# A change to a kernel

A Trainium2 kernel in raw Bass. Each change is traced through the code before it is run; then its result is given, and at the end why.

## The inputs

From the reference program:

~~~python
D_MODEL = 1024
BATCH = 1
SEQ = 256
DEPTH = 1
DEC_BATCH = 1
DEC_SEQ = 2048
PAST_LEN = 128
MIX_POOL = D_MODEL // 4
MIX_LRU = D_MODEL // 2
MIX_CONV = D_MODEL // 4
MIX_WIDTH = MIX_POOL + MIX_LRU + MIX_CONV
IN_COLS = MIX_POOL + 2 * MIX_LRU + 2 * MIX_CONV
POOL_WINDOWS = (2, 4, 8, 16)
POOL_GROUPS = len(POOL_WINDOWS)
POOL_GROUP_WIDTH = MIX_POOL // POOL_GROUPS
LRU_HEADS = 8
LRU_HEAD_DIM = MIX_LRU // LRU_HEADS
LRU_CONV_WIDTH = 4
RG_C = 8.0
CONV_WIDTH = 31
CONV_GROUPS = 4
N_EXPERTS = 16
CAPACITY_FACTOR = 2
D_FF_EXPERT = 11 * D_MODEL // 8
RMS_EPS = 1e-6
GN_EPS = 1e-5
kernel_name = 'hybrid_pool_rglru_conformer_ec_encoder'
~~~

The reference program's inputs, by name, type and shape:

~~~text
x_prompt: float32 [1, 256, 1024]
x_sample: float32 [1, 2048, 1024]
norm1_g: float32 [1, 1024]
w_in: float32 [1, 1024, 1792]
pool_w: float32 [1, 4, 64, 64]
pool_scale: float32 [1, 256]
lru_conv_w: float32 [1, 4, 512]
lru_conv_b: float32 [1, 512]
lru_wa: float32 [1, 2, 8, 64, 64]
lru_ba: float32 [1, 2, 512]
lru_wx: float32 [1, 2, 8, 64, 64]
lru_bx: float32 [1, 2, 512]
lru_lambda: float32 [1, 2, 512]
conv_dw_w: float32 [1, 31, 256]
conv_dw_b: float32 [1, 256]
conv_gn_g: float32 [1, 256]
conv_gn_b: float32 [1, 256]
conv_pw_w: float32 [1, 256, 256]
conv_pw_b: float32 [1, 256]
w_out: float32 [1, 1024, 1024]
norm2_g: float32 [1, 1024]
router_w: float32 [1, 1024, 16]
exp_w_gate: float32 [1, 16, 1024, 1408]
exp_w_up: float32 [1, 16, 1024, 1408]
exp_w_down: float32 [1, 16, 1408, 1024]
final_g: float32 [1024]
~~~

## The kernel

This version passes the check below. Parts that the changes do not touch are left out, as marked.

~~~python
from contextlib import ExitStack
import concourse.bass as bass
from concourse import mybir
F32 = mybir.dt.float32
F32R = mybir.dt.float32r
BF16 = mybir.dt.bfloat16
I32 = mybir.dt.int32
ALU = mybir.AluOpType
ACT = mybir.ActivationFunctionType
AX = mybir.AxisListType
P = 128
D = 1024
KD = D // P
SAMPLE, PROMPT = 2048, 256
T = SAMPLE + PROMPT
NT = T // P
ST = SAMPLE // P
PTL = PROMPT // P
E = 16
FF = 11 * D // 8
KF = FF // P
CAP_S = 2 * SAMPLE // E
CAP_P = 2 * PROMPT // E
SLOTS = CAP_S + CAP_P
# ... lines 25 to 28 left out
ROW = PAD + SAMPLE + PAD + PROMPT + PAD
LO, HI = PAD, ROW - PAD
# ... lines 31 to 38 stand in the diff
C_N = C_CAP + 2 * E
V_DW = 0
# ... lines 41 to 46 left out
L_CW, L_CB, L_BA, L_BX, L_LAM, L_N = 0, 4, 5, 7, 9, 11
V_N = V_LRU + NLRU * L_N
RAW, SPLIT = 6, 5
# ... lines 50 to 56 stand in the diff
        return
    eng.wait_ge(sem, value)
def apart(eng, passed):
    eng.sem_inc(passed, 1)
# ... lines 61 to 63 left out
    def done(self, ins):
        ins.then_inc(self.sem, 1)
        self.n += 1
    def wait(self):
        self.eng.wait_ge(self.sem, self.base + self.n)
    def link(self, ins):
        self.done(ins)
        self.wait()
    def enter(self, i, per):
        self.start = self.base + self.n
        self.base, self.n, self.per = self.start + i * per, 0, per
    def leave(self, count):
        assert self.n == self.per, (self.n, self.per)
        self.base, self.n = self.start + count * self.per, 0
def encoder_layer(nc, x, consts, vecs, norm1_g, w_in, pool_w, lru_wa, lru_wx, conv_pw_w, w_out,
                  norm2_g, router_w, w_gate, w_up, w_down, final_g, y):
    ctx = ExitStack()
    with ctx:
        sem_of = lambda name: ctx.enter_context(nc.semaphore(name))
        base = -(-nc.sbuf_base // 64) * 64
        limit = nc.sbuf_usable_end
        class Region:
            def __init__(self, at):
                self.at = at
            def take(self, name, shape, dt):
                size = 2 if dt == BF16 else 4
                for n in shape[1:]:
                    size *= n
                t = nc.alloc_sbuf_tensor_at(name, shape, dt, offset=self.at)
                self.at = -(-(self.at + size) // 32) * 32
                assert self.at <= limit, (name, self.at, limit)
                return t
        keep = Region(base)
        cst = keep.take("cst", [P, C_N], F32)
        vec = keep.take("vec", [P, V_N], F32)
        tri_bf = keep.take("tri_bf", [P, P], BF16)
        ones_bf = keep.take("ones_bf", [P, P], BF16)
        iota_bf = keep.take("iota_bf", [P, CAP_S], BF16)
        gain_a = keep.take("gain_a", [P, D], F32)
        router = keep.take("router", [P, KD, E], F32)
# ... lines 104 to 113 left out
        gate_cur = keep.take("gate_cur", [P, 3], F32)
        list_sb = keep.take("list_sb", [P, 3, 8], F32)
# ... lines 116 to 121 stand in the diff
        pw_sb = lower.take("pw_sb", [P, 2, 256], F32)
        rows_at = lower.at
        rows = lower.take("rows", [P, 12, ROW], F32)
        n1 = Region(rows_at)
        n1_x = n1.take("n1_x", [P, 4, D], F32)
# ... lines 127 to 142 stand in the diff
        chosen = late.take("chosen", [P, NT, E], BF16)
        pos_e = late.take("pos_e", [P, NT], F32)
# ... lines 145 to 161 stand in the diff
        x_h = s5.take("x_h", [P, KD, SLOTS], F32R)
        x_l = s5.take("x_l", [P, KD, SLOTS], F32R)
        h_h = s5.take("h_h", [P, KF, SLOTS], F32R)
        h_l = s5.take("h_l", [P, KF, SLOTS], F32R)
        gathered = s5.take("gathered", [P, 3, D], F32)
        y_rows_sb = s5.take("y_rows_sb", [P, 3, D], F32)
        yT = s5.take("yT", [P, 2, SLOTS], F32)
# ... lines 169 to 175 stand in the diff
        fin_y = s6.take("fin_y", [P, 2, D], F32)
        fin_sq = s6.take("fin_sq", [P, D], F32)
        ps = ctx.enter_context(nc.psum_tensor("ps", [P, 8, 512], F32))
        mixed = nc.dram_tensor("mixed", [D, T], F32, kind="Internal").ap()
        resid = nc.dram_tensor("resid", [T, D], F32, kind="Internal").ap()
        tokens = nc.dram_tensor("tokens", [T, D], F32, kind="Internal").ap()
        ident = cst[:, C_IDENT:C_IDENT + P]
        mean_w = cst[:, C_MEAN:C_MEAN + P]
        cst_ld = sem_of("cst_ld")
        passed = sem_of("passed")
        gain_a_ld, gain_b_ld = sem_of("gain_a_ld"), sem_of("gain_b_ld")
# ... lines 187 to 193 left out
        sp_ready, sp_set, bf_set = sem_of("sp_ready"), sem_of("sp_set"), sem_of("bf_set")
# ... lines 195 to 199 left out
        mean_full, centred, gn_norm, gn_sil, gn_out = (sem_of(n) for n in
            ("mean_full", "centred", "gn_norm", "gn_sil", "gn_out"))
# ... lines 202 to 213 left out
        mi_hi, mi_lo, out_full, resid_r, s3_sd, s3_hr, s3_tr, s3_eva, s3_evd, rt_full, logit_r = (
            sem_of(n) for n in ("mi_hi", "mi_lo", "out_full", "resid_r", "s3_sd", "s3_hr", "s3_tr",
                                "s3_eva", "s3_evd", "rt_full", "logit_r"))
# ... lines 217 to 223 stand in the diff
        sig_done, rel, hh_done, hl_done = (sem_of(n) for n in ("sig_done", "rel", "hh_done", "hl_done"))
        oh_ready, list_mm, list_ready, list_moved = (sem_of(n) for n in
            ("oh_ready", "list_mm", "list_ready", "list_moved"))
        x_got, x_tr, xh_done, xl_done = (sem_of(n) for n in ("x_got", "x_tr", "xh_done", "xl_done"))
        y_tr, y_out, added = sem_of("y_tr"), sem_of("y_out"), sem_of("added")
        fx_ld = [sem_of(f"fx_ld{p}") for p in range(4)]
        f_sd, f_y = sem_of("f_sd"), sem_of("f_y")
        f_st = [sem_of(f"f_st{p}") for p in range(2)]
        (G_A0, G_G0, G_A1, G_G1, G_P0, G_P1, G_U, G_VAR0, G_GT, G_VAR1, G_PM0, G_PM1, G_PW0, G_PW1,
# ... lines 233 to 241 left out
        W_USED0 = SPLIT
        REL0 = PER_REL = KF + KD
        HH0 = 2
        YTR0 = 2
        YOUT0 = 2
        def over_tiles(e, body, step=None, per=0):
            for t in range(2):
                body(t, t, 0)
            with e.Fori(0, NT // 2 - 2) as i:
                if step:
                    step.enter(i, per)
                for p in range(2):
                    body(2 * i + 2 + p, p, i + 1)
                if step:
                    step.leave(NT // 2 - 2)
            for t in range(NT - 2, NT):
                body(t, t % 2, t // 2)
        def ring_tiles(e, body, step=None, per=0):
# ... lines 260 to 270 left out
        def _(sp_eng):
# ... lines 272 to 339 left out
            store_row(6, 2 + NLRU - 1, 4)
# ... lines 341 to 348 stand in the diff
                apart(e, passed)
                e.dma_start(mix_in[:, p, :, :], mix_v[:, :, bass.ds(t * P, P)]).then_inc(mi_ld[p], 16)
# ... lines 351 to 360 stand in the diff
            def chunk_src(ex, n):
                if n < 2 * KF:
                    w = (w_gate, w_up)[n % 2][bass.ds(ex, 1), :, (n // 2) * P:(n // 2 + 1) * P]
                    return w.rearrange("a (k p) n -> p (a k) n", p=P)
                w = w_down[bass.ds(ex, 1), :, (n - 2 * KF) * P:(n - 2 * KF + 1) * P]
                return w.rearrange("a (k p) n -> p (a k) n", p=P)
            def chunk_load(ex, n):
                k = KD if n < 2 * KF else KF
# ... lines 369 to 384 stand in the diff
                    e.wait_ge(lo_done, CHUNKS * ex + n + 1)
                    apart(e, passed)
                    m = n + RAW
                    chunk_load(ex + m // CHUNKS, m % CHUNKS)
            for n in range(CHUNKS - RAW):
                e.wait_ge(lo_done, CHUNKS * (E - 1) + n + 1)
# ... lines 391 to 418 left out
        def _(pool):
# ... lines 420 to 456 left out
            with e.Fori(0, NLRU) as l:
                e.wait_ge(ge_arg, l + 1)
                e.tensor_tensor(rows[:, 6, mid], rows[:, 6, mid], rows[:, 8, mid], ALU.mult).then_inc(ge_out, 1)
                for d in range(2):
                    e.wait_ge(seg_out, NS * (G_LOOP + PER_L * l + 2 * d + 2))
                    it = rows[:, 1 + 3 * d, mid]
                    e.tensor_tensor(it, it, rows[:, 9, mid], ALU.mult).then_inc(lru_i, 1)
                e.wait_ge(ge_sig, l + 1)
                e.tensor_tensor(rows[:, 8, mid], rows[:, 8, mid], rows[:, 6, mid], ALU.mult).then_inc(ge_out, 1)
            def gather(nx):
                e.wait_ge(list_ready, nx + 1)
                if not (isinstance(nx, int) and nx == 0):
                    e.wait_ge(x_tr, KD * nx)
                apart(e, passed)
                for b in range(3):
                    n = P if b < 2 else CAP_P
                    e.indirect_dma_start(gathered[0:n, b, :], None, tokens,
                                         bass.IndirectOffsetOnAxis(ap=idx_next[0:n, b:b + 1], axis=0)
                                         ).then_inc(x_got, 16)
                e.wait_ge(x_got, 48 * nx + 48)
            def pool_expert(ex, last):
# ... lines 478 to 498 left out
        def _(act):
# ... lines 500 to 625 left out
            def mix_hi(t, p, k):
                e.wait_ge(mi_ld[p], 16 * k + 16)
                wait(e, out_full, 2 * (t - 1))
                e.activation(mix_h[:, p, :, :], mix_in[:, p, :, :], ACT.Copy).then_inc(mi_hi, 1)
            def s3_evac(t, p):
                e.wait_ge(s3_tr, t + 1)
                wait(e, rt_full, t - 1)
                e.activation(s3_hT[:, p, 0:4, :], ps[:, 4, :].rearrange("p (k n) -> p k n", n=P),
                             ACT.Identity).then_inc(s3_eva, 1)
            def s3_tile(t, p, k):
                if not (isinstance(t, int) and t == NT - 1):
                    mix_hi(t + 1, 1 - p, k + p)
                if not (isinstance(t, int) and t == 0):
                    s3_evac(t - 1, 1 - p)
                e.wait_ge(resid_r, 2 * t + 2)
                rms(s3_r[:, p, :], s3_x[:, p, :], 1, p, s3_sd)
            mix_hi(0, 0, 0)
            over_tiles(e, s3_tile, step, 2)
            s3_evac(NT - 1, 1)
            e.wait_ge(sm_max, 1)
            e.activation(aff[:], aff[:], ACT.Exp).then_inc(sm_exp, 1)
            def high(ex, m):
                e.wait_ge(raw_ld[m % RAW], 16 * (PER_SLOT * ex + m // RAW + 1))
                e.wait_ge(w_used, CHUNKS * ex + m + 1)
                k = KD if m % CHUNKS < 2 * KF else KF
                e.activation(w_h[:, m % SPLIT, 0:k * P], raw[:, m % RAW, 0:k * P], ACT.Copy
                             ).then_inc(hi_done, 1)
            def x_high(nx, k):
                e.wait_ge(x_tr, KD * nx + k + 1)
                e.activation(x_h[:, k, :], ps[:, 4, 0:SLOTS], ACT.Copy).then_inc(xh_done, 1)
            def scaled_rows(ex, half):
                e.wait_ge(y_tr, YTR0 + KD * ex + 4 * half + 4)
                for b in range(3):
                    n = P if b < 2 else CAP_P
                    ins = e.activation(y_rows_sb[0:n, b, 512 * half:512 * half + 512], ps[0:n, 5 + b, :],
                                       ACT.Copy, scale=gate_cur[0:n, b:b + 1])
                ins.then_inc(y_out, 1)
            def act_expert(ex, last):
                for n in range(CHUNKS):
                    if not (last and n + AHEAD >= CHUNKS):
                        high(ex, n + AHEAD)
                    if n < 2 * KF and n % 2 == 0:
                        j = n // 2
                        e.wait_ge(w_used, W_USED0 + CHUNKS * ex + n + 1)
                        e.wait_ge(rel, REL0 + PER_REL * ex + j - 1)
                        e.activation(sig[:, j % 2, :], ps[:, 2 * (j % 2), 0:SLOTS], ACT.Sigmoid
                                     ).then_inc(sig_done, 1)
                    if 2 <= n <= 2 * KF and n % 2 == 0:
                        j = n // 2 - 1
                        e.wait_ge(rel, REL0 + PER_REL * ex + j + 1)
                        e.activation(h_h[:, j, :], hid[:, j % 2, :], ACT.Copy).then_inc(hh_done, 1)
                    if n >= 2 * KF and not last:
                        x_high(ex + 1, n - 2 * KF)
                    if n == 2 * KF + 4:
                        e.wait_ge(list_moved, 2 * ex + 2)
                        scaled_rows(ex, 0)
                scaled_rows(ex, 1)
# ... lines 683 to 695 left out
        def _(pe):
# ... lines 697 to 723 left out
            def z_tile(g, n_tile, between=()):
                slot = n_tile % 2 if isinstance(n_tile, int) else n_tile[1]
                for s, (t0, c0, n) in enumerate(SEG):
                    wait(e, seg_out, NS * (g - 1) + s + 1)
                    for k in range(KD):
                        ins = e.matmul(ps[:, s, 0:n], w_ring[:, slot, k, :], normT[:, k, t0:t0 + n],
                                       start=k == 0, stop=k == KD - 1)
                    ins.then_inc(seg_full, 1)
                    for at, work in between:
                        if at == s:
                            work()
# ... lines 735 to 746 stand in the diff
                    wait(e, seg_out, NS * ((G_VAR0, G_VAR1)[i] - 1) + s + 1)
                    e.wait_ge(squared, NS * i + s + 1)
                    e.matmul(ps[:, s, 0:n], mean_w, rows[:, (0, 3)[i], c0:c0 + n],
# ... lines 750 to 760 stand in the diff
                e.wait_ge(pooled, i + 1)
                segments(G_PM0 + i, lambda s, t0, c0, n: [(bd_pool[:, i, :], rows[:, 10 + i, c0:c0 + n])])
# ... lines 763 to 815 left out
            e.wait_ge(gain_b_ld, 32)
# ... lines 817 to 832 stand in the diff
                for first, end in ((0, ST), (ST, NT)):
                    for t in range(first, end - 1):
                        n = end - 1 - t
                        ins = e.matmul(ps[:, 6, (t + 1) * E:end * E].rearrange("p (t e) -> p t e", e=E),
# ... lines 837 to 844 left out
            def slot_list(nx):
# ... lines 846 to 849 left out
                for b in range(3):
                    n = P if b < 2 else CAP_P
                    tiles = range(ST) if b < 2 else range(ST, NT)
                    for t in tiles:
                        c = b * P if b < 2 else 0
                        ins = e.matmul(ps[0:n, 4, 8 * b:8 * b + 5], onehot[:, t, c:c + n], moving[:, t, :],
                                       start=t == tiles[0], stop=t == tiles[-1])
                ins.then_inc(list_mm, 1)
            def x_turn(nx, k):
                if k == 0:
                    e.wait_ge(list_ready, nx + 1)
                    e.wait_ge(x_got, 48 * nx + 48)
                else:
                    e.wait_ge(xl_done, KD * nx + k)
                for b in range(3):
                    n = P if b < 2 else CAP_P
                    ins = e.transpose(ps[:, 4, b * P:b * P + n], gathered[0:n, b, k * P:(k + 1) * P],
                                      cst[0:n, C_IDENT:C_IDENT + n])
                ins.then_inc(x_tr, 1)
            def y_turn(ex, dd):
                e.wait_ge(rel, REL0 + PER_REL * ex + KF + dd + 1)
                if dd % 4 == 0:
                    e.wait_ge(y_out, YOUT0 + 2 * ex + dd // 4)
                for b in range(3):
                    n = P if b < 2 else CAP_P
                    ins = e.transpose(ps[0:n, 5 + b, (dd % 4) * P:(dd % 4 + 1) * P],
                                      yT[:, dd % 2, b * P:b * P + n], ident)
                ins.then_inc(y_tr, 1)
            def pe_expert(ex, last):
                for n in range(CHUNKS):
                    e.wait_ge(lo_done, CHUNKS * ex + n + 1)
# ... lines 881 to 883 left out
                    if n < 2 * KF:
                        j = n // 2
                        bank = 2 * (j % 2) + n % 2
                        if n == 0:
                            e.wait_ge(xl_done, KD * ex + KD)
                        if n % 2 == 0:
                            e.wait_ge(rel, REL0 + PER_REL * ex + (j - 1 if j >= 2 else 2 * j - 2))
                        m = 0
                        for k in range(KD):
                            for lhs, rhs in ((wl, x_h), (wh, x_l), (wh, x_h)):
                                m += 1
                                ins = e.matmul(ps[:, bank, 0:SLOTS], lhs(k), rhs[:, k, :],
# ... lines 896 to 906 stand in the diff
                        for k in range(KF):
                            if dd == 0 and k == KF - 1:
                                e.wait_ge(hl_done, KF * ex + KF)
# ... lines 910 to 928 left out
        def _(dve):
# ... lines 930 to 946 left out
            def n1_tile(t, q, k):
                p = q % 2
                e.wait_ge(n1_sd, t + 1)
                normed(n1_h[:, p, :], n1_x[:, q, :], gain_a, 0, q,
                       lambda: wait(e, n1_tr, t - 1)).then_inc(n1_hr, 1)
                if not (isinstance(t, int) and t == 0):
                    n1_evac(t - 1, 1 - p)
            ring_tiles(e, n1_tile, step, 4)
            n1_evac(NT - 1, 1)
            e.tensor_copy(tri_bf[:], cst[:, C_TRI:C_TRI + P]).then_inc(bf_set, 1)
            e.tensor_copy(ones_bf[:], cst[:, C_ONES:C_ONES + P]).then_inc(bf_set, 1)
            e.tensor_copy(iota_bf[:], cst[:, C_IOTA:C_IOTA + CAP_S]).then_inc(bf_set, 1)
            e.tensor_copy(moving[:, :, 0:2], cst[:, C_ID:C_ID + 2 * NT].rearrange("p (t c) -> p t c", c=2)
                          ).then_inc(bf_set, 1)
            e.memset(list_sb[:], 0.0).then_inc(bf_set, 1)
# ... lines 962 to 975 left out
            step.link(e.scalar_tensor_tensor(out=S(7), in0=S(4), scalar=2.0, in1=S(7),
                                             op0=ALU.mult, op1=ALU.add))
            e.tensor_scalar(S(5), S(7), 4.0, None, ALU.mult).then_inc(sp_set, 1)
# ... lines 979 to 990 stand in the diff
                e.tensor_tensor(rows[:, v, mid], rows[:, v, mid], rows[:, 1, mid], ALU.mult).then_inc(glu, 1)
# ... lines 992 to 995 left out
                for k in range(1, 31):
                    ins = e.scalar_tensor_tensor(out=rows[:, c, mid], in0=rows[:, v, LO - 15 + k:HI - 15 + k],
                                                 scalar=tap(k), in1=rows[:, c, mid],
                                                 op0=ALU.mult, op1=ALU.add)
                    if k < 30:
                        step.link(ins)
# ... lines 1002 to 1009 stand in the diff
                step.link(e.tensor_scalar(c, u[:, LO - 2:HI - 2], at(L_CW), at(L_CB), ALU.mult, ALU.add))
                for k in range(1, 4):
                    ins = e.scalar_tensor_tensor(out=c, in0=u[:, LO - 2 + k:HI - 2 + k], scalar=at(L_CW + k),
# ... lines 1013 to 1017 left out
            def gn_mult(i):
                e.wait_ge(gn_norm, i + 1)
                e.wait_ge(centred, NS * (i + 1))
                e.tensor_tensor(rows[:, C[i], mid], rows[:, C[i], mid], rows[:, V[i], mid], ALU.mult
                                ).then_inc(gn_sil, 1)
            def gn_silu(i):
                e.wait_ge(gn_aff, i + 1)
# ... lines 1025 to 1031 stand in the diff
            e.wait_ge(seg_out, NS * (G_U + 1))
            e.wait_ge(pooled, 2)
# ... lines 1034 to 1093 left out
            def s3_tile(t, p, k):
# ... lines 1095 to 1099 left out
                for h in range(2):
# ... lines 1101 to 1103 left out
                                    ).then_inc(resid_r, 1)
                    if h == 0 and not first:
                        s3_evac(t - 1, 1 - p)
                e.wait_ge(s3_sd, t + 1)
                def free():
                    wait(e, tok_st[p], 16 * k)
                    wait(e, s3_tr, t - 1)
                normed(s3_h[:, p, :], s3_r[:, p, :], gain_b, 1, p, free).then_inc(s3_hr, 1)
                if not first:
                    s3_logits(t - 1)
            e.wait_ge(gain_b_ld, 32)
# ... lines 1115 to 1119 left out
            spread = lambda ap, n: ap.unsqueeze(2).to_broadcast([P, NT, n])
            step.link(e.tensor_reduce(smax[:, 0, :], aff[:], AX.X, ALU.max))
            e.tensor_tensor(aff[:], aff[:], spread(smax[:, 0, :], E), ALU.subtract).then_inc(sm_max, 1)
# ... lines 1123 to 1154 stand in the diff
            e.wait_ge(rk_out, 1)
# ... lines 1156 to 1185 left out
            def read_list(nx):
                e.wait_ge(list_mm, nx + 1)
                wait(e, list_moved, 2 * nx)
# ... lines 1189 to 1191 left out
                step.done(e.tensor_tensor(list_tmp[:], list_sb[:, :, 2], list_sb[:, :, 3], ALU.add))
                step.link(e.scalar_tensor_tensor(out=idx_next[:], in0=list_sb[:, :, 0], scalar=float(P),
                                                 in1=list_sb[:, :, 1], op0=ALU.mult, op1=ALU.add))
                e.tensor_tensor(gate_next[:], list_tmp[:], list_sb[:, :, 4], ALU.add).then_inc(list_ready, 1)
            def x_low(nx, k):
                e.wait_ge(xh_done, KD * nx + k + 1)
                e.tensor_tensor(x_l[:, k, :], ps[:, 4, 0:SLOTS], x_h[:, k, :].bitcast(F32), ALU.subtract
                                ).then_inc(xl_done, 1)
            def dve_expert(ex, last):
                for n in range(CHUNKS):
                    if not (last and n + AHEAD >= CHUNKS):
                        low(ex, n + AHEAD)
                    if 2 <= n <= 2 * KF and n % 2 == 0:
                        j = n // 2 - 1
                        e.wait_ge(hh_done, HH0 + KF * ex + j + 1)
                        e.tensor_tensor(h_l[:, j, :], hid[:, j % 2, :], h_h[:, j, :].bitcast(F32),
                                        ALU.subtract).then_inc(hl_done, 1)
                    if n < 2 * KF and n % 2 == 1:
# ... lines 1210 to 1214 left out
                        e.wait_ge(hh_done, HH0 + KF * ex + j - 1)
                        e.tensor_tensor(hid[:, j % 2, :], u, sig[:, j % 2, :], ALU.mult).then_inc(rel, 1)
                    if n == 8 and not last:
                        one_hots(ex + 1)
                    if n == 14 and not last:
                        read_list(ex + 1)
                    if n >= 2 * KF:
# ... lines 1222 to 1228 stand in the diff
                e.wait_ge(tok_st[p], 16 * NT // 2)
# ... lines 1230 to 1248 left out
def shape_constants(np):
    c = np.zeros((P, C_N), np.float32)
    p = np.arange(P)
    c[:, C_IDENT:C_IDENT + P] = np.eye(P)
# ... lines 1253 to 1258 stand in the diff
    ids[:, :, 1] = p[:, None]
# ... lines 1260 to 1303 left out
~~~

## The check

Each version is built for the chip and then run in the instruction-level simulator with its race detector on. The run must end, and the outputs must be finite and agree with the reference within bounds. A version can fail by a data race, a semaphore race, a deadlock, NaN or inf, wrong values, a read of memory that it has not written, or a refusal by the build. The simulator fills memory that was never written with NaN and refuses most reads of bytes that still belong to an earlier tile. The race detector takes semaphore waits and drains, with what follows from them, as order. Queue order serves between TensorE's matmuls and transposes, except in the row-tile case below; on another engine it does not order a compute instruction's write after an earlier compute instruction's read, whatever the distance. It also counts as data races, when nothing orders them, two engines on one PSUM bank and 32-partition quadrant, reads included; two matmuls from different row tiles of one tiling mode into one bank and quadrant; and two Pool instructions in which different Q7 cores both read or both write the same 16 partitions, the cores being counted from each operand's start partition. A wait on an engine's compute instruction covers its earlier compute instructions. Most reads of SBUF or PSUM bytes last written under another tensor's name are refused, padding included.

## Change 1, to the kernel above

~~~diff
--- before.py
+++ after.py
@@ -31,8 +31,8 @@
 SEQ = [(PAD, SAMPLE), (PAD + SAMPLE + PAD, PROMPT)]
 SEG = [(512 * s, PAD + 512 * s, 512) for s in range(SAMPLE // 512)] + [(SAMPLE, SEQ[1][0], PROMPT)]
 NS = len(SEG)
-C_IDENT, C_MEAN, C_TRI, C_ONES, C_IOTA = 0, 128, 256, 384, 512
-C_ID = 768
+C_IDENT, C_MEAN, C_TRI, C_ONES, C_SAME, C_IOTA = 0, 128, 256, 384, 512, 640
+C_ID = 896
 C_EDGE = C_ID + 2 * NT
 C_INVW = C_EDGE + 32
 C_CAP = C_INVW + 2
@@ -50,7 +50,7 @@
 AHEAD = SPLIT - 1
 CHUNKS = 2 * KF + KD
 PER_SLOT = CHUNKS // RAW
-LATE = 4 * D + 4 * (3 * NT * E + 5 * 2 * E + 3 * NT) + 2 * 6 * NT * E + 512
+LATE = 4 * (3 * NT * E + 2 * 2 * E + 3 * NT + 6 * P) + 2 * (6 * NT * E + 3 * P) + 768
 GELU_K = 1.5957691216057308
 def wait(eng, sem, value):
     if isinstance(value, int) and value <= 0:
@@ -116,6 +116,7 @@
         list_tmp = keep.take("list_tmp", [P, 3], F32)
         lower = Region(keep.at)
         normT = lower.take("normT", [P, KD, T], F32)
+        w_ring_at = lower.at
         w_ring = lower.take("w_ring", [P, 2, KD, P], F32)
         bd_w = lower.take("bd_w", [P, 4, P], F32)
         bd_pool = lower.take("bd_pool", [P, 2, P], F32)
@@ -127,16 +128,22 @@
         n1_h = n1.take("n1_h", [P, 2, D], F32)
         n1_sq = n1.take("n1_sq", [P, D], F32)
         late = Region(limit - LATE)
-        gain_b = late.take("gain_b", [P, D], F32)
         aff = late.take("aff", [P, NT, E], F32)
         slot_of = late.take("slot_of", [P, NT, E], F32)
         gate_parts = late.take("gate_parts", [P, NT, E, 3], BF16)
         gate_f = late.take("gate_f", [P, NT, E], F32)
         smax = late.take("smax", [P, 2, NT], F32)
-        thr = late.take("thr", [P, 2 * E], I32)
-        cand = late.take("cand", [P, 2 * E], I32)
-        bit = late.take("bit", [P, 2 * E], I32)
-        hit = late.take("hit", [P, 2 * E], I32)
+        aff_t = late.take("aff_t", [P, 3, P], F32)
+        over_t = late.take("over_t", [P, 3, P], BF16)
+        same_e = late.take("same_e", [P, P], F32R)
+        found = late.take("found", [P, 2], F32R)
+        cand = late.take("cand", [P, 2, 2], I32)
+        next_bit = late.take("next_bit", [P, 2], I32)
+        two_bits = late.take("two_bits", [P, 2], I32)
+        with_bit = late.take("with_bit", [P, 2], I32)
+        hit = late.take("hit", [P, 2], I32)
+        thr_row = late.take("thr_row", [E, 2, P], F32)
+        thr = late.take("thr", [P, 2 * E], F32)
         need = late.take("need", [P, 2 * E], F32)
         over = late.take("over", [P, NT, E], BF16)
         same = late.take("same", [P, NT, E], BF16)
@@ -145,17 +152,19 @@
         s3 = Region(keep.at)
         wo_h = s3.take("wo_h", [P, KD, D], F32R)
         wo_l = s3.take("wo_l", [P, KD, D], F32R)
+        s3_hT = s3.take("s3_hT", [P, 2, KD, P], F32)
         assert s3.at <= keep.at + KD * T * 4
-        s3 = Region(rows_at)
+        s3 = Region(w_ring_at)
         mix_in = s3.take("mix_in", [P, 2, KD, P], F32)
         mix_h = s3.take("mix_h", [P, 2, KD, P], F32R)
         mix_l = s3.take("mix_l", [P, 2, KD, P], F32R)
         s3_x = s3.take("s3_x", [P, 2, D], F32)
         s3_r = s3.take("s3_r", [P, 2, D], F32)
         s3_h = s3.take("s3_h", [P, 2, D], F32)
-        s3_hT = s3.take("s3_hT", [P, 2, KD, P], F32)
-        raw = s3.take("raw", [P, RAW, KF * P], F32)
-        assert s3.at <= limit - LATE
+        gain_b = s3.take("gain_b", [P, D], F32)
+        raw_at = limit - LATE - RAW * KF * P * 4
+        assert s3.at <= raw_at, (s3.at, raw_at)
+        raw = Region(raw_at).take("raw", [P, RAW, KF * P], F32)
         s5 = Region(keep.at)
         w_h = s5.take("w_h", [P, SPLIT, KF * P], F32R)
         w_l = s5.take("w_l", [P, SPLIT, KF * P], F32R)
@@ -169,7 +178,6 @@
         sig = s5.take("sig", [P, 2, SLOTS], F32)
         hid = s5.take("hid", [P, 2, SLOTS], F32)
         onehot = s5.take("onehot", [P, NT, CAP_S], BF16)
-        raw_at = rows_at + 4 * (2 * KD * P * 3 + 2 * D * 3 + 2 * KD * P)
         assert s5.at <= raw_at, (s5.at, raw_at)
         s6 = Region(keep.at)
         fin_x = s6.take("fin_x", [P, 4, D], F32)
@@ -217,7 +225,8 @@
         resid_st = [sem_of(f"resid_st{p}") for p in range(2)]
         tok_st = [sem_of(f"tok_st{p}") for p in range(2)]
         sm_max, sm_exp = sem_of("sm_max"), sem_of("sm_exp")
-        th_ge, th_cnt = sem_of("th_ge"), sem_of("th_cnt")
+        aff_ready, aff_turned = sem_of("aff_ready"), sem_of("aff_turned")
+        th_ge, th_cnt, thr_ready, thr_wide = (sem_of(n) for n in ("th_ge", "th_cnt", "thr_ready", "thr_wide"))
         rk_in, rk_out = sem_of("rk_in"), sem_of("rk_out")
         raw_ld = [sem_of(f"raw_ld{r}") for r in range(RAW)]
         hi_done, lo_done, w_used = sem_of("hi_done"), sem_of("lo_done"), sem_of("w_used")
@@ -341,8 +350,6 @@
             for s in range(4):
                 e.wait_ge(mix_st[s], 32)
             e.wait_ge(mix_st[4], 32 * NLRU)
-            e.dma_start(gain_b[:], norm2_g.partition_broadcast(P)).then_inc(gain_b_ld, 16)
-            e.dma_start(router[:], router_w.rearrange("(k p) n -> p k n", p=P)).then_inc(gain_b_ld, 16)
             mix_v = mixed.rearrange("(k p) t -> p k t", p=P)
             def s3_load(t, p):
                 wait(e, mi_lo, t - 1)
@@ -351,10 +358,11 @@
                 wait(e, s3_sd, t - 1)
                 apart(e, passed)
                 e.dma_start(s3_x[:, p, :], x_rows(t)).then_inc(s3x_ld[p], 16)
-            def s3_store(t, p):
+            def resid_store(t, p):
                 e.wait_ge(resid_r, 2 * t + 2)
                 apart(e, passed)
                 e.dma_start(resid[bass.ds(t * P, P), :], s3_r[:, p, :]).then_inc(resid_st[p], 16)
+            def tokens_store(t, p):
                 e.wait_ge(s3_hr, t + 1)
                 apart(e, passed)
                 e.dma_start(tokens[bass.ds(t * P, P), :], s3_h[:, p, :]).then_inc(tok_st[p], 16)
@@ -369,16 +377,20 @@
                 e.dma_start(raw[:, n % RAW, 0:k * P].rearrange("p (k n) -> p k n", k=k),
                             chunk_src(ex, n)).then_inc(raw_ld[n % RAW], 16)
             e.wait_ge(wo_lo, KD)
+            e.dma_start(gain_b[:], norm2_g.partition_broadcast(P)).then_inc(gain_b_ld, 16)
+            e.dma_start(router[:], router_w.rearrange("(k p) n -> p k n", p=P)).then_inc(gain_b_ld, 16)
             s3_load(0, 0)
             s3_load(1, 1)
             for n in range(RAW):
                 chunk_load(0, n)
             with e.Fori(0, NT // 2 - 1) as i:
                 for p in range(2):
-                    s3_store(2 * i + p, p)
+                    resid_store(2 * i + p, p)
                     s3_load(2 * i + p + 2, p)
-            s3_store(NT - 2, 0)
-            s3_store(NT - 1, 1)
+                    tokens_store(2 * i + p, p)
+            for t in (NT - 2, NT - 1):
+                resid_store(t, t % 2)
+                tokens_store(t, t % 2)
             e.dma_start(gain_a[:], final_g.partition_broadcast(P)).then_inc(gain_a_ld, 16)
             with e.Fori(0, E - 1) as ex:
                 for n in range(CHUNKS):
@@ -735,12 +747,13 @@
             def z_first(g, n, between=()):
                 e.wait_ge(w_ld[n % 2], 16 * (n // 2 + 1))
                 z_tile(g, n, between)
-            def mean_of(i):
+            def mean_of(i, *segs):
                 e.wait_ge(conv_done, i + 1)
-                for s, (t0, c0, n) in enumerate(SEG):
+                for s in segs:
+                    t0, c0, n = SEG[s]
                     q = NS * i + s
-                    wait(e, centred, q - 1)
-                    e.matmul(ps[:, 5 + q % 2, 0:n], mean_w, rows[:, (2, 4)[i], c0:c0 + n],
+                    wait(e, centred, q - 2)
+                    e.matmul(ps[:, 5 + q % 3, 0:n], mean_w, rows[:, (2, 4)[i], c0:c0 + n],
                              start=True, stop=True).then_inc(mean_full, 1)
             def var_of(i):
                 for s, (t0, c0, n) in enumerate(SEG):
@@ -750,11 +763,11 @@
                              start=True, stop=True).then_inc(seg_full, 1)
             for n, g in enumerate((G_A0, G_G0, G_A1, G_G1, G_P0)):
                 z_first(g, n)
-            mean_of(0)
-            z_first(G_P1, 5)
+            mean_of(0, 0, 1, 2)
+            z_first(G_P1, 5, between=((2, lambda: mean_of(0, 3, 4)),))
             z_first(G_U, 6)
             var_of(0)
-            z_first(G_GT, 7, between=((1, lambda: mean_of(1)),))
+            z_first(G_GT, 7, between=((0, lambda: mean_of(1, 0, 1, 2)), (1, lambda: mean_of(1, 3, 4))))
             var_of(1)
             e.wait_ge(bdp_ld, 80)
             for i in range(2):
@@ -817,16 +830,26 @@
             over_tiles(e, s3_tile)
             s3_turn(NT - 1, 1)
             s3_logits(NT - 1, 1)
-            e.wait_ge(bf_set, 3)
+            e.wait_ge(bf_set, 5)
             def count(mask):
                 for c, tiles in ((0, range(ST)), (E, range(ST, NT))):
                     for t in tiles:
                         ins = e.matmul(ps[:, 7, c:c + E], ones_bf[:], mask[:, t, :],
                                        start=t == tiles[0], stop=t == tiles[-1])
                 return ins
+            e.wait_ge(aff_ready, 1)
+            for h in range(2):
+                e.transpose(ps[:, 7, h * P:(h + 1) * P],
+                            aff[:, 8 * h:8 * h + 8, :].rearrange("p t e -> p (t e)"), ident)
+            e.transpose(ps[0:PTL * E, 7, 2 * P:3 * P], aff[:, ST:NT, :].rearrange("p t e -> p (t e)"), ident
+                        ).then_inc(aff_turned, 1)
             with e.Fori(0, 30) as it:
-                e.wait_ge(th_ge, 2 * it + 2)
-                count(over).then_inc(th_cnt, 1)
+                e.wait_ge(th_ge, it + 1)
+                e.matmul(ps[:, 6, 0:2], same_e[:], found[:], start=True, stop=True).then_inc(th_cnt, 1)
+            e.wait_ge(thr_ready, 2)
+            for g in range(2):
+                ins = e.transpose(ps[:, 6, g * E:(g + 1) * E], thr_row[:, g, :], cst[0:E, C_IDENT:C_IDENT + E])
+            ins.then_inc(thr_wide, 1)
             def ranks(mask):
                 e.matmul(ps[:, 6, 0:NT * E], tri_bf[:], mask[:].rearrange("p t e -> p (t e)"),
                          start=True, stop=False, skip_group_check=True)
@@ -896,11 +919,11 @@
                                                start=m == 1, stop=m == 3 * KD)
                     else:
                         dd = n - 2 * KF
-                        bank = dd % 4
-                        if dd < 4:
-                            e.wait_ge(rel, REL0 + PER_REL * ex + KF - (dd // 2))
+                        bank = 2 + dd % 2
+                        if dd < 2:
+                            e.wait_ge(rel, REL0 + PER_REL * ex + KF - 1)
                         else:
-                            e.wait_ge(rel, REL0 + PER_REL * ex + KF + dd - 3)
+                            e.wait_ge(rel, REL0 + PER_REL * ex + KF + dd - 1)
                         if dd == 0:
                             e.wait_ge(hl_done, KF * ex + KF - 1)
                         m = 0
@@ -979,12 +1002,13 @@
             e.tensor_scalar(S(6), S(7), -8.0, None, ALU.mult).then_inc(sp_set, 1)
             mid = slice(LO, HI)
             V, C, G = (0, 3), (2, 4), (1, 5)
-            def centre(i):
-                for s, (t0, c0, n) in enumerate(SEG):
+            def centre(i, *segs):
+                for s in segs:
+                    t0, c0, n = SEG[s]
                     q = NS * i + s
                     e.wait_ge(mean_full, q + 1)
                     seg = rows[:, C[i], c0:c0 + n]
-                    e.tensor_tensor(seg, seg, ps[:, 5 + q % 2, 0:n], ALU.subtract).then_inc(centred, 1)
+                    e.tensor_tensor(seg, seg, ps[:, 5 + q % 3, 0:n], ALU.subtract).then_inc(centred, 1)
             for i in range(2):
                 e.wait_ge(seg_out, NS * (2 * i + 2))
                 v, c = V[i], C[i]
@@ -1002,8 +1026,10 @@
                     else:
                         ins.then_inc(conv_done, 1)
                         e.wait_ge(conv_done, i + 1)
+                    if i == 1 and k == 9:
+                        centre(0, 0, 1, 2)
                     if i == 1 and k == 20:
-                        centre(0)
+                        centre(0, 3, 4)
             def lru_conv(l):
                 at = lambda n: vec[:, bass.ds(V_LRU + l * L_N + n, 1)]
                 u, c = rows[:, 7, :], rows[:, 9, mid]
@@ -1025,7 +1051,7 @@
                 e.tensor_tensor(rows[:, V[i], mid], rows[:, C[i], mid], rows[:, G[i], mid], ALU.mult
                                 ).then_inc(gn_out, 1)
             gn_mult(0)
-            centre(1)
+            centre(1, 0, 1, 2, 3, 4)
             gn_silu(0)
             gn_mult(1)
             gn_silu(1)
@@ -1123,32 +1149,54 @@
             e.wait_ge(sm_exp, 1)
             step.link(e.tensor_reduce(smax[:, 0, :], aff[:], AX.X, ALU.add))
             step.link(e.reciprocal(smax[:, 1, :], smax[:, 0, :]))
-            step.link(e.tensor_tensor(aff[:], aff[:], spread(smax[:, 1, :], E), ALU.mult))
+            e.tensor_tensor(aff[:], aff[:], spread(smax[:, 1, :], E), ALU.mult).then_inc(aff_ready, 1)
+            e.wait_ge(aff_ready, 1)
             part = lambda n: gate_parts[:, :, :, n]
             step.link(e.tensor_copy(part(0), aff[:]))
             step.link(e.tensor_tensor(gate_f[:], aff[:], part(0), ALU.subtract))
             step.link(e.tensor_copy(part(1), gate_f[:]))
             step.link(e.tensor_tensor(gate_f[:], gate_f[:], part(1), ALU.subtract))
             step.link(e.tensor_copy(part(2), gate_f[:]))
+            step.done(e.memset(cand[:, 0, :], 1 << 29))
+            step.done(e.memset(next_bit[:], 1 << 28))
+            step.done(e.memset(two_bits[:], 3 << 28))
+            step.done(e.tensor_copy(same_e[:], cst[:, C_SAME:C_SAME + P]))
+            step.link(e.memset(aff_t[:, 2, :], -1.0))
+            e.wait_ge(aff_turned, 1)
+            step.done(e.tensor_copy(aff_t[:, 0:2, :], ps[:, 7, 0:2 * P].rearrange("p (h n) -> p h n", n=P)))
+            step.link(e.tensor_copy(aff_t[0:PTL * E, 2, :], ps[0:PTL * E, 7, 2 * P:3 * P]))
+            caps = cst[:, C_CAP:C_CAP + 2 * E:E]
+            with e.Fori(0, 15) as i:
+                step.enter(i, 14)
+                for p in range(2):
+                    now, then = cand[:, p, :], cand[:, 1 - p, :]
+                    lim = now.bitcast(F32)
+                    step.done(e.tensor_scalar(over_t[:, 0:2, :], aff_t[:, 0:2, :], lim[:, 0:1], None,
+                                              ALU.is_ge, ALU.add, accum_out=found[:, 0:1]))
+                    e.tensor_scalar(over_t[:, 2, :], aff_t[:, 2, :], lim[:, 1:2], None,
+                                    ALU.is_ge, ALU.add, accum_out=found[:, 1:2]).then_inc(th_ge, 1)
+                    step.done(e.tensor_tensor(then, now, two_bits[:], ALU.bitwise_xor))
+                    step.done(e.tensor_tensor(with_bit[:], now, next_bit[:], ALU.bitwise_or))
+                    step.wait()
+                    step.done(e.tensor_scalar(next_bit[:], next_bit[:], 1, None, ALU.logical_shift_right))
+                    step.done(e.tensor_scalar(two_bits[:], two_bits[:], 1, None, ALU.logical_shift_right))
+                    e.wait_ge(th_cnt, 2 * i + p + 1)
+                    step.link(e.tensor_tensor(hit[:], ps[:, 6, 0:2], caps, ALU.is_ge))
+                    apart(e, passed)
+                    step.link(e.copy_predicated(then, hit[:], with_bit[:]))
+                step.leave(15)
+            for g in range(2):
+                e.tensor_copy(thr_row[:, g, :], cand[0:E, 0, g:g + 1].bitcast(F32).to_broadcast([E, P])
+                              ).then_inc(thr_ready, 1)
+            e.wait_ge(thr_wide, 1)
+            step.link(e.tensor_copy(thr[:], ps[:, 6, 0:2 * E]))
             groups = ((slice(0, ST), slice(0, E), ST), (slice(ST, NT), slice(E, 2 * E), PTL))
             def compare(out, op, ready, lim):
                 for tiles, cols, n in groups:
                     lims = lim[:, cols].unsqueeze(1).to_broadcast([P, n, E])
                     e.tensor_tensor(out[:, tiles, :], aff[:, tiles, :], lims, op).then_inc(ready, 1)
             cap = cst[:, C_CAP:C_CAP + 2 * E]
-            step.link(e.memset(thr[:], 0))
-            step.link(e.memset(bit[:], 1 << 29))
-            with e.Fori(0, 30) as it:
-                step.enter(it, 4)
-                step.link(e.tensor_tensor(cand[:], thr[:], bit[:], ALU.bitwise_or))
-                compare(over, ALU.is_ge, th_ge, cand[:].bitcast(F32))
-                step.link(e.tensor_scalar(bit[:], bit[:], 1, None, ALU.logical_shift_right))
-                e.wait_ge(th_cnt, it + 1)
-                step.link(e.tensor_tensor(hit[:], ps[:, 7, 0:2 * E], cap, ALU.is_ge))
-                apart(e, passed)
-                step.link(e.copy_predicated(thr[:], hit[:], cand[:]))
-                step.leave(30)
-            lim = thr[:].bitcast(F32)
+            lim = thr[:]
             compare(over, ALU.is_gt, rk_in, lim)
             compare(same, ALU.is_equal, rk_in, lim)
             e.wait_ge(rk_in, 4)
@@ -1222,7 +1270,7 @@
                         dd = n - 2 * KF
                         e.wait_ge(w_used, W_USED0 + CHUNKS * ex + n + 1)
                         e.wait_ge(y_tr, YTR0 + KD * ex + dd - 1)
-                        e.tensor_copy(yT[:, dd % 2, :], ps[:, dd % 4, 0:SLOTS]).then_inc(rel, 1)
+                        e.tensor_copy(yT[:, dd % 2, :], ps[:, 2 + dd % 2, 0:SLOTS]).then_inc(rel, 1)
                         if not last:
                             x_low(ex + 1, dd)
             for p in range(2):
@@ -1253,6 +1301,7 @@
     c[:, C_MEAN:C_MEAN + P] = (p[:, None] // 64 == p[None, :] // 64) / 64.0
     c[:, C_TRI:C_TRI + P] = p[:, None] < p[None, :]
     c[:, C_ONES:C_ONES + P] = 1
+    c[:, C_SAME:C_SAME + P] = p[:, None] % E == p[None, :] % E
     c[:, C_IOTA:C_IOTA + CAP_S] = np.arange(CAP_S)
     ids = np.zeros((P, NT, 2))
     ids[:, :, 0] = np.arange(NT)
~~~

### Trace

1. Hunks in order.
- Constants: `C_SAME` = 512, `C_IOTA` 640, `C_ID` 896; `LATE` is re-summed.
- `w_ring_at` is recorded. `late` loses `gain_b` and `bit`, and gains `aff_t`, `over_t`, `same_e`, `found`, `next_bit`, `two_bits`, `with_bit`, `thr_row`; `thr` becomes F32.
- `s3_hT` moves behind `wo_l`; `s3` starts at `w_ring_at`; `gain_b` and `raw` move.
- New semaphores: `aff_ready`, `aff_turned`, `thr_ready`, `thr_wide`.
- SP: the `gain_b` and `router` loads move after `wo_lo`; the store is split in two.
- PE and DVE: `mean_of` and `centre` take segments and use banks 5 to 7.
- PE: transposes of `aff`, a search matmul, transposes of `thr_row`; down-projection banks become 2 and 3.
- DVE: new threshold search; `yT` reads banks 2 and 3.
- Host: `C_SAME` is filled.

2. Space. `LATE` = 4·(864+64+54+768) + 2·(1728+384) + 768 = 7000+4224+768 = 11992. Takes rounded to 32: 1152, 1152, 1728, 1152, 160, 1536, 768, 512, six of 32, 1024, 128, 128, 576, 576, 576, 96, in total 11456, plus up to 31 at the first take. It fits. Is `limit - LATE` aligned? 11992 is 24 modulo 32, so `aff` and `raw` (`RAW·KF·P·4` = 33792 below) start at a multiple of 8 if `limit` is a multiple of 32. The old value was 4096+4312+3456+512 = 12376, also 24 modulo 32, but there the first take was `gain_b` and `raw` was aligned. The Trainium skill, "SBUF — State Buffer", requires a start at a multiple of the element size, which holds. `wo_h`, `wo_l` and `s3_hT` take 32768·2+8192 = 73728 = `KD*T*4`, so the assert holds with equality. Whether `s5` ends below `raw_at` cannot be checked, since lines of `keep` are left out and `limit` is not printed; `raw_at` sits directly under `late`.

3. Moved regions. `mix_in` now covers `w_ring` (8192 bytes), `mix_h` covers `bd_w`, `bd_pool`, `pw_sb` and the head of `rows`. Are the earlier readers finished? `s3_load(0, 0)` follows the waits on all `mix_st` and `wo_lo`. The mix stores carry results of the matmuls reading those weights; their own waits are left out. `s3_hT` lies in the tail of `normT`, written after `s3_tr`, which follows the same loads. `gain_b` is loaded after both waits, and PE and DVE wait `gain_b_ld` 32 for both DMAs. `late` overlaps the end of `rows` as before and is written only in or after stage 3.

4. Store split. Trip i = 0, p = 0: `resid_store(0)` waits `resid_r` 2, `s3_load(2)` waits `mi_lo` 1 and `s3_sd` 1, `tokens_store(0)` waits `s3_hr` 1. None of these producers needs `tokens_store(0)`: `free` waits `tok_st[p]` for the tile two back. Is `s3_x[:, p]` free? `rms` on ACT touches `s3_x[:, p]` and `s3_sd` ≥ t−1 covers tile t−2; the DVE read is covered by `resid_r` ≥ 2(t−2)+2 just before. The dropped `s3_hr` wait guarded nothing in the loaded slots.

5. Means. q = 0,1,2 go to banks 5,6,7 with no wait. q = 3 takes bank 5 and waits `centred` 1, which is q = 0; q = 4 takes bank 6 and waits 2. DVE runs `centre(0,0,1,2)` at i = 1, k = 9, needing `mean_full` 3, issued after `G_P0`. q = 5,6,7 use banks 7,5,6 and wait 3,4,5; q = 8, 9 use banks 7,5 and wait 6, 7, supplied by `centre(1, ...)` after `gn_mult(0)`, which depends on `var_of(0)`, issued before `G_GT`. No cycle shows. The lines that would show whether the first norm stage uses bank 7 are left out.

6. Transposes of `aff`. PE waits `aff_ready` 1, then writes bank 7 columns 0 to 383, the third on 32 partitions. `aff_ready` follows the whole softmax chain, hence the last logit read on DVE. DVE reads bank 7 only after `aff_turned`, which sits on the last transpose. Partition index is t·16+e, so p % 16 is the expert, matching `C_SAME`. `aff_t[:, 2, :]` is set to −1 on all partitions, linked, then overwritten on 0 to 31; −1 never passes a positive limit.

7. Search ordering. Per p there are seven `step` increments (1+2+2+1+1), 14 per trip, matching `enter(i, 14)`. `th_ge` reaches 30; PE waits it+1, DVE waits `th_cnt` 2i+p+1. The wait on `th_ge` covers the earlier write to `found[:, 0:1]`. `step.wait()` after `with_bit` covers the reads of `next_bit` and `two_bits` before the shifts. The next pass writes `found` after `th_cnt`; the next matmul into bank 6 follows `th_ge`, issued after the linked `hit` read. The write to `then` follows the links of the previous pass. `cand[:, 1]` is written by the xor before it is read.

8. Search values. Pass 0: now = 2^29, miss gives now xor 3<<28 = 2^28, hit gives 2^29|2^28. Pass 28: `next_bit` 1, `two_bits` 3. Pass 29: `next_bit` 0, `two_bits` 1, so a miss clears bit 0. After pass 29 (p = 1) the result is in `cand[:, 0]`, which `thr_row` reads. The transposes give [128,16] per group in bank 6 columns 0 to 31. `caps` takes columns `C_CAP` and `C_CAP+16`. Counts per partition are at most 256, totals 2048, small integers.

9. New operands. `found` is an F32R `accum_out` over a two-dimensional free pattern, with a BF16 main output and `None` as second scalar. The Trainium skill, "DVE: scalar operands, raw-bit mode, write accounting and state across instructions", says accumulator reads reject int32; `found` is not int32. On float32r accumulators and a float32r matmul of two columns the Trainium skill does not say. Both matmul operands are DVE-written F32R. `caps` is a strided SBUF input beside one PSUM input, which is legal.

10. Bank 6 and 7 hand-over. The `thr` copy is linked before `compare` raises `rk_in`; PE's `ranks` wait is left out. The `thr_row` transposes wait `thr_ready` 2, after the last `hit` link.

11. Down banks. Base B = 19+19·ex; `rel` = B+j+1 after `hid` j, B+11+dd+1 after `yT` dd. dd = 0, 1 use banks 2, 3, last used by j = 9; wait B+10 covers `hid` j = 9, which follows its sigmoid. dd = 2 waits B+12, the copy of dd = 0; dd = 7 waits B+17, the copy of dd = 5. Next expert, base B' = B+19: j = 0 waits B'−2 and writes banks 0, 1, last read at j = 10 (B+11). j = 1 waits B'+0, covering dd = 7 (B+19), before writing banks 2, 3. While DVE copies bank 2, PE writes bank 3.

12. Weighing. No printed line shows an unordered access, a cycle or a wrong index. The riskiest new access is PE's read of `found`, closed by `e.wait_ge(th_ge, it + 1)`, with the rewrite closed by `th_cnt`. The open risks are the build's treatment of the F32R accumulator and whether `s5` fits under `raw_at`. The forecast is a pass.

Verdict before the run: it passes the check (chance of passing: 62 in 100).

### Result

The version passed the check.

## Why change 1 passed

A near version was refused by the build:

~~~text
AssertionError: matmul: the stationary operand (lhsT) lowers to [[288, 128], [32, 8], [1, 16]], which must be a [K, M] pattern with exactly one free dimension (got 3 dims including the partition dim); slice or rearrange lhsT so its free dims merge (the compiler back end: "RHS AP can only have one free dimension")
  line 1381, in kernel: encoder_layer(nc, *args)
  line 731, in encoder_layer: @block.tensor
  line 866, in _: e.transpose(ps[:, 7, h * P:(h + 1) * P],
~~~

From that version to this one (the hunks that bear on the fault; 22 others are left out):

~~~diff
--- before.py
+++ after.py
@@ -865,5 +841,5 @@
             for h in range(2):
                 e.transpose(ps[:, 7, h * P:(h + 1) * P],
-                            aff[:, h:ST:2, :], ident)
+                            aff[:, 8 * h:8 * h + 8, :].rearrange("p t e -> p (t e)"), ident)
             e.transpose(ps[0:PTL * E, 7, 2 * P:3 * P], aff[:, ST:NT, :].rearrange("p t e -> p (t e)"), ident
                         ).then_inc(aff_turned, 1)
~~~

The tightest place is the new TensorE transpose of `aff`. The near version's message states the rule: the stationary operand must be a [K, M] pattern with exactly one free dimension, and it names the transpose's data operand as that operand. None of the Trainium skill's text on matmul operands states this limit.

`aff` is [128, 18, 16], so a partition row is 288 elements. The near version passed `aff[:, h:ST:2, :]`, every second tile. That lowers to `[[288, 128], [32, 8], [1, 16]]`: eight runs of 16 elements, 32 apart. A step of 32 over runs of 16 cannot merge, and the build refused it.

This version passes `aff[:, 8 * h:8 * h + 8, :].rearrange("p t e -> p (t e)")`. Eight adjacent tiles step by 16, equal to the run length, so they merge into one run of 128. `aff[:, ST:NT, :]` merges the same way into 32.

The values are unaffected by which tiles share a transpose: output partition is (t mod 8)·16+e, so `p % E` is the expert, as `C_SAME` assumes, and `accum_out=found[:, 0:1]` sums both halves. Ordering rests on `aff_ready`, `aff_turned`, `th_ge` and `th_cnt`. The near version's other edits were not run, and behaviour on a chip was not run.

The trace in hindsight. No step alone decided it: steps 6 to 8 closed ordering and values, but neither step 6 nor step 9 tested the transposes' free dimensions, the rule the near version broke.

Step 6, "Partition index is t·16+e": it is (t mod 8)·16+e, at most 127; p % 16 still holds. Step 5, q = 5,6,7 "wait 3,4,5; q = 8, 9 ... supplied by `centre(1, ...)`" is right. Other counts recompute (11992, 11456, 73728, 14 per trip).

Steps 2, 3, 5 and 10 rested on left-out lines. The pass settles, for build and simulator only, whether `s5` fits under `raw_at`, the F32R `accum_out`, the two-column F32R matmul and the start alignment of `raw`.

To carry over. When a change feeds a slice of a three-dimensional SBUF tensor to a TensorE transpose, write out its [step, count] pairs and check that the free dimensions merge into one, which, with an inner step of 1 and both counts above 1, needs the outer step to equal the inner run's length.
